# A change to a kernel

A Trainium2 kernel in raw Bass. Each change is traced through the code before it is run; then its result is given, and at the end why.

## The inputs

From the reference program:

~~~python
D_MODEL = 1024
BATCH = 1
SEQ = 1024
DEPTH = 1
DEC_BATCH = 8
DEC_SEQ = 1
PAST_LEN = 8192
PAGE_SIZE = 128
MIX_WIDTH = D_MODEL
ML_HEADS = 4
ML_WIDTH = MIX_WIDTH // 2
ML_DK = ML_WIDTH // ML_HEADS
ML_DV = ML_DK
ML_CHUNK = 128
CONV_WIDTH = 4
HG_HEADS = 4
HG_WIDTH = MIX_WIDTH - ML_WIDTH
HG_DK = HG_WIDTH // HG_HEADS
HG_DV = HG_DK
HG_CHUNK = 64
ML_COLS = 4 * ML_WIDTH + 2 * ML_HEADS
HG_COLS = 4 * HG_WIDTH
IN_COLS = ML_COLS + HG_COLS
N_GROUPS = 4
EXPERTS_PER_GROUP = 4
N_EXPERTS = N_GROUPS * EXPERTS_PER_GROUP
TOP_K_IN_GROUP = 2
EXPERT_FF = D_MODEL // 4
DEEPNORM_ALPHA = (2 * DEPTH) ** 0.25
DEEPNORM_BETA = (8 * DEPTH) ** -0.25
LN_EPS = 1e-5
RMS_EPS = 1e-6
kernel_name = "hymba_mlstm_hgrn2_hmoe_step"
F32 = jnp.float32
~~~

The reference program's inputs, by name, type and shape:

~~~text
x_prompt: float32 [1, 1024, 1024]
x_sample: float32 [8, 1, 1024]
state_conv: float32 [1, 8, 3, 1024]
state_ml_C: float32 [1, 8, 4, 128, 128]
state_ml_n: float32 [1, 8, 4, 128]
state_ml_m: float32 [1, 8, 4]
state_hg_S: float32 [1, 8, 4, 128, 128]
w_in: float32 [1, 1024, 4104]
b_in: float32 [1, 4104]
conv_w: float32 [1, 4, 1024]
conv_b: float32 [1, 1024]
ml_norm_g: float32 [1, 512]
hg_lower_bounds: float32 [1, 512]
hg_norm_g: float32 [1, 512]
w_out: float32 [1, 1024, 1024]
ln1_g: float32 [1, 1024]
ln1_b: float32 [1, 1024]
w_router_group: float32 [1, 1024, 4]
b_router_group: float32 [1, 4]
w_router_expert: float32 [1, 1024, 16]
b_router_expert: float32 [1, 16]
w_gate: float32 [1, 16, 1024, 256]
w_up: float32 [1, 16, 1024, 256]
w_down: float32 [1, 16, 256, 1024]
ln2_g: float32 [1, 1024]
ln2_b: float32 [1, 1024]
~~~

## The kernel

This version passes the check below. Parts that the changes do not touch are left out, as marked.

~~~python
from contextlib import ExitStack
import numpy as np
import concourse.bass as bass
from concourse import mybir
F32 = mybir.dt.float32
I32 = mybir.dt.int32
U32 = mybir.dt.uint32
U8 = mybir.dt.uint8
ALU = mybir.AluOpType
ACT = mybir.ActivationFunctionType
X = mybir.AxisListType.X
P = 128
D = 1024
Y_SHIFTED = 7
NP_, NS = 1024, 8
NT = NP_ + NS
KD = D // P
NCH = NP_ // P
H = 4
DV1 = P + 1
PIECE = NT // 3
HB = H * NS
LEVELS = [64, 32, 16, 8, 4, 2, 1]
NLEV = len(LEVELS)
# ... lines 25 to 30 stand in the diff
AFTER_SPREAD = (2, 3)
NE = NG * NJ
FF = 256
ROWS = 32
STREAMS = P // ROWS
LEAD = NE // STREAMS
STEPS = (2 * NT + NE * (ROWS - 1)) // ROWS // STREAMS
TILES = STREAMS * STEPS
assert TILES * ROWS > 2 * NT + NE * (ROWS - 1) - ROWS and STEPS % 2 == 0
ALPHA = 2 ** 0.25
LN_EPS, RMS_EPS = 1e-5, 1e-6
KSCALE = P ** -0.5
# ... lines 43 to 48 left out
def constants():
    i = np.arange(P)
    c = {
        "ident": np.eye(P),
# ... lines 53 to 78 left out
    masks.append(np.eye(P, dtype=bool))
# ... lines 80 to 86 left out
def _program(nc, t, ctx):
# ... lines 88 to 97 left out
    SC = sb("scratch", [P, 9728])
    R = sb("router", [P, 384])
    SM = sb("small", [P, SMALL])
    PS = ctx.enter_context(nc.psum_tensor("psum", [P, 8, 512], F32))
# ... lines 102 to 104 left out
    ident, ones = const("ident"), const("ones")
# ... lines 106 to 130 left out
    raw = [SC[:, 0:3 + NT], SC[:, 1036:1036 + 3 + NT]]
    cacc = SC[:, 2072:2072 + NP_]
    g3 = SC[:, 3100:3100 + NP_]
# ... lines 134 to 137 left out
    buf = lambda n: SC[:, n * 512:(n + 1) * 512].rearrange("p (h t) -> p h t", h=H)
    dmat, qd, kw, hbuf, sq = (buf(n) for n in range(5))
    vext = [SC[:, 2560 + n * 516:2560 + (n + 1) * 516].rearrange("p (h v) -> p h v", h=H) for n in range(2)]
    ogate = SC[:, 3592:4104].rearrange("p (h t) -> p h t", h=H)
    Cst = SC[:, 4104:4620].rearrange("p (h v) -> p h v", h=H)
    negM = SC[0:H, 4620:5644]
    gcol = SC[:, 5644:6412].rearrange("p (c r) -> p c r", c=NCH)
    bias = SC[:, 6656:7680]
# ... lines 146 to 148 left out
    zrow = SC[:, 4620:4876], SC[:, 4876:5132]
    xrows = [SC[:, 4608:5632], SC[:, 6656:7680]]
    xTt = SC[:, 5632:6656].rearrange("p (k t) -> p k t", k=KD)
    ln_gb = SC[:, 7680:9728].rearrange("p (g n) -> p g n", g=2)
# ... lines 153 to 161 left out
    XF = xT[:, :, :].rearrange("p k t -> p (k t)")
    C0 = XF[:, 0:4096].rearrange("p (e v) -> p e v", e=HB)
    S0 = W[:, 0].rearrange("p k n -> p (k n)").rearrange("p (e v) -> p e v", e=HB)
    states_early = [W[:, n].rearrange("p k n -> p (k n)").rearrange("p (e v) -> p e v", e=HB) for n in (1, 2)]
    tile32 = lambda at, n=0: SC[:, at + n * HB:at + (n + 1) * HB]
    squares, both_rstd = SC[:, 8832:8832 + 2 * HB], SC[:, 5696:5696 + 2 * HB]
    q_dots, decay_args = SC[:, 9216:9216 + 2 * HB], SC[:, 9280:9280 + 3 * HB]
# ... lines 169 to 180 left out
    dots_rows = [SC[:, 5132 + n * P:5260 + n * P] for n in range(2)]
    q_apart = [SC[:, 7680:8704], SC[:, 5632:6656]]
    v_piece = SC[:, 7168:8192].rearrange("p (b v) -> p b v", b=NS)
    v_dram = nc.dram_tensor("sample_v_rows", (2 * H, NS * P), F32).ap()
    by_hb = lambda ap: ap.rearrange("p (h b) -> p h b", h=H)
    x1_dram = nc.dram_tensor("x1_rows", (NT, D), F32).ap()
# ... lines 187 to 190 left out
    w_up = [w.rearrange("p (k f) -> p k f", k=KD) for w in (CF[:, 0:2048], CF[:, 2048:4096], GF[:, 2048:4096], XF[:, 6144:8192])]
    w_down = [w.rearrange("p (k n) -> p k n", k=2) for w in (CF[:, 4096:6144], CF[:, 6144:8192], QF[:, 0:2048], QF[:, 2048:4096])]
    lanes = [slice(q * ROWS, (q + 1) * ROWS) for q in range(STREAMS)]
    xg = [SC[:, n * D:(n + 1) * D] for n in range(2)]
    xgT = [SC[:, (2 + n) * D:(3 + n) * D].rearrange("p (k t) -> p k t", k=KD) for n in range(2)]
    ysb = [SC[:, (4 + n) * D:(5 + n) * D] for n in range(2)] + [XF[:, (4 + n) * D:(5 + n) * D] for n in range(2)]
    silu, hid = SC[:, 6144:6400], SC[:, 6400:6656]
    hidT = SC[:, 6656:6912].rearrange("p (k t) -> p k t", k=2)
    slots_sb = SC[:, 768:768 + P]
    y_slots = nc.dram_tensor("y_slots", (STEPS * P, D), F32).ap()
# ... lines 201 to 215 left out
    pos_i = route_tile(2 * NTT).bitcast(I32)
# ... lines 217 to 231 left out
    gexp, ghot, scr, leg, leg2 = (work(NTT, 4) for _ in range(5))
    hot = [work(NTT, 4) for _ in range(2)]
    ex = [work(NTT, NE) for _ in range(2)]
    slotp = work(NTT, NE)
    esum, upto, later_chunk = (work(NE, NTT) for _ in range(3))
    lead_rows = work(NTT, STREAMS)
    lead_step = work(STREAMS)
    le_m = work(NTT, 4, 4)
    n_e, nt_e, end_e, base_e = (work(NE) for _ in range(4))
    nt_i = work(NE).bitcast(I32)
    ends = work(NE)
    tile_col = work(1)
# ... lines 244 to 251 stand in the diff
    fsd, fshift = GF[:, 160:160 + NTT], GF[:, 176:176 + NTT]
    class Semaphores:
        pass
    s = Semaphores()
    def sem(name):
        return ctx.enter_context(nc.semaphore(name))
    s.consts_in = sem("consts_in")
    s.params_in = sem("params_in")
    s.x_in0 = sem("x_in0")
    s.x_in1 = sem("x_in1")
    s.x_in2 = sem("x_in2")
    s.x_in3 = sem("x_in3")
# ... lines 264 to 271 stand in the diff
    s.w_in3 = sem("w_in3")
    s.w_in4 = sem("w_in4")
    s.w_in5 = sem("w_in5")
    s.w_in6 = sem("w_in6")
    s.w_in7 = sem("w_in7")
    s.dve_step = sem("dve_step")
    s.act_step = sem("act_step")
    s.pool_step = sem("pool_step")
    s.projected = sem("projected")
    s.proj_read = sem("proj_read")
    s.gates_z = sem("gates_z")
    s.forget_ln = sem("forget_ln")
# ... lines 284 to 312 left out
    s.h_ready = sem("h_ready")
    s.h_sq = sem("h_sq")
    s.ssq_ready = sem("ssq_ready")
    s.rstd_ready = sem("rstd_ready")
    s.hn_ready = sem("hn_ready")
    s.c_ready = sem("c_ready")
    s.zs_proj = sem("zs_proj")
    s.zs_read = sem("zs_read")
    s.outputs = sem("outputs")
    s.masks_made = sem("masks_made")
    s.dots = sem("dots")
    s.num_rows = sem("num_rows")
# ... lines 325 to 331 stand in the diff
    s.esum_ready = sem("esum_ready")
    s.g_exp = sem("g_exp")
    s.gt_biased = sem("gt_biased")
    s.gt_exp = sem("gt_exp")
    s.gt_proj = sem("gt_proj")
    s.hgs_ready = sem("hgs_ready")
    s.hidT_ready = sem("hidT_ready")
    s.hid_ready = sem("hid_ready")
    s.hid_turned = sem("hid_turned")
    s.i_proj = sem("i_proj")
    s.i_ready = sem("i_ready")
# ... lines 343 to 373 left out
    s.route_exp = sem("route_exp")
    s.routed = sem("routed")
    s.s_upd = sem("s_upd")
    s.sgates_arg = sem("sgates_arg")
    s.sgates_exp = sem("sgates_exp")
    s.silu_ready = sem("silu_ready")
    s.slots = sem("slots")
    s.slots_part = s.gates_part
    s.slots_copied = s.gates_copied
    s.tile_column = s.forget_ln
    s.tile_row = s.gates_spread
    s.sq_in = sem("sq_in")
    s.sq_sum = sem("sq_sum")
    s.srstd = sem("srstd")
    s.state_in = sem("state_in")
    s.state_added = sem("state_added")
    s.experts_known = sem("experts_known")
    s.tiles_known = sem("tiles_known")
    s.gate_done = sem("gate_done")
    s.up_done = sem("up_done")
    s.w_gate_in = sem("w_gate_in")
    s.w_up_in = sem("w_up_in")
    s.w_down_in = sem("w_down_in")
    s.x1_ready = sem("x1_ready")
    s.x1_turned = sem("x1_turned")
    s.x1_turned_read = sem("x1_turned_read")
    s.x1_written = sem("x1_written")
    s.x_in = sem("x_in")
    s.xgT_ready = sem("xgT_ready")
    s.xg_in0 = sem("xg_in0")
    s.xg_in1 = sem("xg_in1")
# ... lines 405 to 411 stand in the diff
    s.yg_in0 = sem("yg_in0")
    s.yg_in1 = sem("yg_in1")
    s.yg_in2 = sem("yg_in2")
# ... lines 415 to 420 stand in the diff
    def out_dma(eng, dst, src):
        eng.dma_start(dst, src).then_inc(s.outputs, 16)
        outs[0] += 1
    def chain(eng, sem):
        n = [0]
        def link(ins):
            n[0] += 1
            ins.then_inc(sem, 1)
            eng.wait_ge(sem, n[0])
        return link
    def teller(eng):
        told = {}
        def tell(ins, sem):
            told[sem] = told.get(sem, 0) + 1
            ins.then_inc(sem, 1)
            eng.wait_ge(sem, told[sem])
# ... lines 437 to 444 left out
    mask_words = SC[:, 7680:7680 + (NLEV + 1) * P]
    sel = SC[:, 8704:8704 + H * P].rearrange("p (h m) -> p h m", h=H)
    wgt = SC[:, 4200:4200 + KD * 32].rearrange("p (k e) -> p k e", k=KD)
    gates_sum = SC[:, 1040:1040 + NT]
    hf_units = W[:, 0].rearrange("p k e -> p (k e)").rearrange("p (j k e) -> p j k e", j=4, k=KD)
    X_LOADS = [range(0, 1), range(1, 2), range(2, 4), range(4, 6), range(6, 8)]
    x_sems = [s.x_in0, s.x_in1, s.x_in2, s.x_in3, s.x_in4]
    w_units = t["w_in"][0].rearrange("p (j k e) -> p j k e", j=4, k=KD)
    ROW_ORDER = [NCH] + list(range(NCH))
    def x_rows(c):
        return P if c < NCH else NS
    def place(c):
        return ROW_ORDER.index(c)
    def xrow_of(c):
        return xrows[1] if c == NCH - 1 else xrows[0]
    def sync_rest(sp):
# ... lines 461 to 468 left out
        sp.dma_start(bias, t["b_row"][:, 1024:2048].partition_broadcast(P).rearrange("p a n -> p (a n)")).then_inc(s.bias2_in, 16)
        for kind, name in enumerate(("C0", "S0")):
            sp.dma_start(states_early[kind], t[name].rearrange("p h b v -> p (h b) v")).then_inc(s.state_in, 16)
# ... lines 472 to 482 left out
        def load_x(c):
            r = x_rows(c)
            sp.dma_start(xrow_of(c)[0:r], t["x"][c * P:c * P + r]).then_inc(s.x_last_in if c == NCH - 1 else s.x_in, 16)
        for n, c in enumerate(ROW_ORDER):
# ... lines 487 to 497 left out
            elif c == NCH:
                load_x(c)
                sp.wait_ge(s.mixS_ready, 2)
                out_dma(sp, t["out_n_s"].rearrange("p h b -> p (h b)"), n0)
# ... lines 502 to 504 left out
            if c == NCH - 1:
                sp.wait_ge(s.hgs_ready, NCH)
                out_dma(sp, t["out_S_p"], Sst)
# ... lines 508 to 511 left out
            r = x_rows(c)
# ... lines 513 to 515 left out
    def samples_product(pe, bank, groups):
        for k in range(KD):
            for j in range(4):
                half = slice(j % 2 * 256, j % 2 * 256 + 256)
                i = nc.tensor.matmul(PS[32 * j:32 * j + NS, bank, 0:256], xT[:, k, NP_:NT], w_slot(groups[j // 2])[:, k, half],
                                     start=(k == 0), stop=(k == KD - 1))
        i.then_inc(s.zs_proj, 1)
    def samples_turn(pe, count, quarters, bank):
        pe.wait_ge(s.zs_row, 4 * count)
        for half in range(2):
            i = nc.tensor.transpose(PS[:, bank, half * P:(half + 1) * P], quarters[:, half * P:(half + 1) * P], ident)
# ... lines 527 to 537 left out
        tell(nc.vector.tensor_copy(zs[:, e:e + 8].rearrange("p (j h) b -> p j h b", h=2), turned), s.zs_read)
    DOTS_BANK = [6, 7]
    turned_dots = lambda kind: PS[:, DOTS_BANK[kind], 128:256].rearrange("p (h r) -> p h r", h=H)[:, :, 0:NS]
    both_squares = PS[:, 7, 384:384 + 2 * HB]
    sums = [PS[:, 4, n * HB:(n + 1) * HB] for n in range(3)]
    def spread_q(kind):
        return q_apart[kind].rearrange("p (h r) -> p h r", h=H)[:, :, 0:(NS - 1) * 33 + 1:33]
    def samples_sums(pe, kind):
        pe.wait_ge(s.dots_in, kind + 1)
        if kind == 0:
            nc.tensor.matmul(PS[:, 4, 0:2 * HB], ones, q_dots, start=True, stop=True)
        else:
            nc.tensor.matmul(sums[2], ones, TH[0], start=True, stop=True)
    def samples_dots(pe, kind):
        pe.wait_ge(s.dots_in, kind + 1)
        pe.wait_ge(s.state_in, 32)
        for b in range(NS):
            for h in range(H):
                e = h * NS + b
                i = nc.tensor.matmul(PS[32 * h:32 * h + 32, DOTS_BANK[kind], 256:256 + P], q_apart[kind][:, e * 32:(e + 1) * 32],
                                     states_early[kind][:, e], start=(b == 0), stop=(b == NS - 1))
        i.then_inc(s.num_rows, 1)
    def turn_dots(pe, kind):
        pe.wait_ge(s.rows_copied, kind + 1)
        nc.tensor.transpose(PS[:, DOTS_BANK[kind], P:2 * P], dots_rows[kind], ident).then_inc(s.dots, 1)
    def samples_squares(pe):
        pe.wait_ge(s.sq_in, 2)
        nc.tensor.matmul(both_squares, ones, squares, start=True, stop=True).then_inc(s.sq_sum, 1)
    def samples_gates(dve, link, tell):
        v, hb = nc.vector, by_hb
        a, dd, dec, nm = T[7], T[8], T[9], T[10]
        li, lf, mb = gs[:, :, 0], gs[:, :, 1], gs[:, :, 2]
        link(v.tensor_tensor(hb(a), li, lf, ALU.subtract))
        link(v.tensor_tensor(hb(T[6]), hb(a), mb, ALU.max))
        link(v.tensor_tensor(dd, a, T[6], ALU.subtract))
        link(v.tensor_tensor(hb(dec), mb, hb(T[6]), ALU.subtract))
# ... lines 574 to 632 left out
    def tensor_rest(pe):
        mm = nc.tensor.matmul
# ... lines 635 to 637 left out
        def turn_x1(c):
            r = x_rows(c)
# ... lines 640 to 642 left out
            for k in range(KD):
                i = nc.tensor.transpose(PS[:, 4 + k // 4, (k % 4) * P:(k % 4) * P + r], xrow_of(c)[0:r, k * P:(k + 1) * P], ident[0:r, 0:r])
            i.then_inc(s.x1_turned, 1)
        def route(c):
            r = x_rows(c)
            pe.wait_ge(s.x1_turned_read, place(c) + 1)
            pe.wait_ge(s.mixer_in, 16 * 4)
            for k in range(KD):
                i = mm(PS[0:r, 5, 0:NG + NE], xTt[:, k, 0:r], w_r[:, k, :], start=(k == 0), stop=(k == KD - 1))
            i.then_inc(s.routed, 1)
        def turn_outputs(c):
            pe.wait_ge(s.on_ready, c + 1)
            for h in range(H):
                i = nc.tensor.transpose(hp(4, h), hmix[:, h], ident)
            i.then_inc(s.o_turned, 1)
        def project_in(c, part):
# ... lines 659 to 670 left out
            for k in range(4 * (part % 2), 4 * (part % 2) + 4):
                i = mm(PS[:, bank, :], xT[:, k, c * P:(c + 1) * P], w_slot(g)[:, k, :], start=(k == 0), stop=(k == KD - 1))
            if part % 2:
                i.then_inc((s.gt_proj, s.i_proj)[part // 2], 1)
        def project_out(c, part):
# ... lines 676 to 680 left out
            for e in range(4 * (part % 2), 4 * (part % 2) + 4):
                lhs = CC[:, e, tok] if e < 4 else Q[:, e - 4, tok]
                i = mm(PS[:, 6 + n, :], lhs, w_out[:, e, n * 512:(n + 1) * 512], start=(e == 0), stop=(e == 7))
            if part == 3:
                i.then_inc(s.mixed, 1)
        def project_out_samples():
            pe.wait_ge(s.mixS_ready, 2)
            pe.wait_ge(s.mixer_in, 16 * 4)
            for e in range(8):
                for j in range(4):
                    i = mm(PS[32 * j:32 * j + NS, 6, 0:256], mixS[:, e, :], w_out[:, e, j * 256:(j + 1) * 256], start=(e == 0), stop=(e == 7))
            i.then_inc(s.mixed, 1)
        for c in range(NCH):
            tok = slice(c * P, (c + 1) * P)
            for l in range(NLEV + 1):
# ... lines 696 to 705 left out
                for h in range(H):
                    if l < NLEV:
                        i = mm(hp(2 + n % 2, h), xl[:, h], xl[:, h], start=True, stop=True)
                    else:
                        i = mm(hp(2 + n % 2, h), K[:, h, tok], Q[:, h, tok], start=True, stop=True)
                i.then_inc(s.levels, 1)
                if l == 1 and c >= 2:
                    pe.wait_ge(s.hgs_ready, c)
                    route(ROW_ORDER[c - 2])
                if l == 3 and c >= 1:
                    turn_outputs(c - 1)
                if l == 5:
                    pe.wait_ge(s.kend_ready, c + 1)
                    pe.wait_ge(s.i_ready, c + 1)
                    for h in range(H):
                        i = nc.tensor.transpose(hp(0, h), kend[:, h], ident)
                    i.then_inc(s.kend_turned, 1)
                if l == (7 if c == 1 else 6) and c >= 1:
                    pe.wait_ge(s.o_turned_read, c)
                    pe.wait_ge(s.hgs_ready, c)
                    turn_x1(ROW_ORDER[c - 1])
# ... lines 727 to 753 left out
            for h in range(H):
                i = mm(hp(4, h), amat[:, h], ibuf[:, h], start=True, stop=(c == 0))
                if c >= 1:
                    i = mm(hp(4, h), qdec[:, h], Sst[:, h], start=False, stop=True)
            i.then_inc(s.o_num, 1)
            pe.wait_ge(s.kend_tm, c + 1)
            for h in range(H):
                i = mm(hp(5, h), kend[:, h], ibuf[:, h], start=True, stop=True)
# ... lines 762 to 764 left out
        for n in range(2):
            for e in range(H):
                mm(PS[:, 6 + n, :], CC[:, e, last], w_out[:, e, n * 512:(n + 1) * 512], start=(e == 0), stop=False)
        turn_outputs(NCH - 1)
        pe.wait_ge(s.o_turned_read, NCH)
        for n in range(2):
            for e in range(H, 2 * H):
                i = mm(PS[:, 6 + n, :], Q[:, e - H, last], w_out[:, e, n * 512:(n + 1) * 512], start=False, stop=(e == 7))
# ... lines 773 to 780 left out
        mm(PS[:, 6, 0:NTT * NE], const("before"), esum.rearrange("p e i -> p (e i)"), start=True, stop=True)
        mm(PS[:, 7, 0:NTT * NE], ones, esum.rearrange("p e i -> p (e i)"), start=True, stop=True).then_inc(s.ranked, 1)
        tensor_moe(pe)
    def scalar_rest(act, link, tell):
        A = nc.scalar.activation
        by_h = lambda ap: ap.rearrange("p (h t) -> p h t", h=H)
        def ln_scale(c):
            r = x_rows(c)
# ... lines 789 to 791 left out
        def x1_evacuate(c):
            r = x_rows(c)
            act.wait_ge(s.x1_turned, place(c) + 1)
            if place(c) >= 1:
                act.wait_ge(s.routed, place(c))
# ... lines 797 to 838 left out
        for c in range(NCH):
# ... lines 840 to 845 left out
            for l in range(2, NLEV + 2):
# ... lines 847 to 854 left out
                if l == (4 if c == 1 else 2) and c >= 1:
                    ln_scale(ROW_ORDER[c - 1])
# ... lines 857 to 865 left out
                if l == 8 and c >= 1:
                    x1_evacuate(ROW_ORDER[c - 1])
# ... lines 868 to 877 left out
    def pool_rest(pool, link, tell):
        g = nc.gpsimd
        def ln_gain(c):
            r = x_rows(c)
# ... lines 882 to 886 left out
        def ln_shift(c):
            r = x_rows(c)
            row = xrow_of(c)[0:r]
            tell(g.tensor_tensor(row, row, ln_gb[0:r, 1], ALU.add), s.x1_ready)
        def level_scale(n):
# ... lines 892 to 896 left out
            for half, src in ((0, K), (1, Q)):
                x = xlev[n % 2].rearrange("p h (n w b) -> p h n w b", w=2, b=b)[:, :, :, half]
                y = src[:, :, c * P:(c + 1) * P].rearrange("p h (n w b) -> p h n w b", w=2, b=b)[:, :, :, half]
# ... lines 900 to 902 left out
        for c in range(NCH):
            pool.wait_ge(s.kend_exp, c + 1)
            tell(g.tensor_tensor(kend, kend, K[:, :, c * P:(c + 1) * P], ALU.mult), s.kend_ready)
            for l in range(2, NLEV + 2):
                level_scale(NLEV * c + l)
                late = 1 if c == 1 else 0
                if l == 4 + late and c >= 1:
                    ln_gain(ROW_ORDER[c - 1])
                if l == 5 + late and c >= 1:
                    ln_shift(ROW_ORDER[c - 1])
        pool_moe(pool, link, tell)
    def vector_rest(dve, link, tell):
        v = nc.vector
        by_h = lambda ap: ap.rearrange("p (h t) -> p h t", h=H)
        link(v.memset(R[:, 180:360], 0.0))
        dve.wait_ge(s.h_turned, NCH)
        dve.wait_ge(s.masks_made, 1)
        def residual_sum(c):
            r = x_rows(c)
# ... lines 922 to 928 stand in the diff
                for n in range(2):
                    half = row[:, n * 512:(n + 1) * 512]
                    i = v.scalar_tensor_tensor(half, half, ALPHA, PS[:, 6 + n, :], ALU.mult, ALU.add)
            else:
                for j in range(4):
                    quarter = row[0:r, j * 256:(j + 1) * 256]
                    i = v.scalar_tensor_tensor(quarter, quarter, ALPHA, PS[32 * j:32 * j + r, 6, 0:256], ALU.mult, ALU.add)
            tell(i, s.residual)
            for n in range(2):
                i = v.bn_stats(stats[0:r, n], row[0:r, n * 512:(n + 1) * 512])
            link(i)
            tell(v.bn_aggr(mv[0:r], stats[0:r]), s.moments)
        def residual_norm(c):
            r = x_rows(c)
            row = xrow_of(c)[0:r]
            dve.wait_ge(s.lstd_ready, place(c) + 1)
            tell(v.tensor_scalar(row, row, mv[0:r, 0:1], lstd[0:r], ALU.subtract, ALU.mult), s.normed)
        def residual_norm_alone(c):
            row = xrow_of(c)
            link(v.scalar_tensor_tensor(row, row, mv[:, 0:1], ln_gb[:, 0], ALU.subtract, ALU.mult))
# ... lines 949 to 951 left out
        def logits(c):
            r = x_rows(c)
            dve.wait_ge(s.routed, place(c) + 1)
# ... lines 955 to 959 left out
        def level_arg(n):
# ... lines 961 to 969 left out
            v.tensor_tensor(xv[:, :, :, 0], ref, gv[:, :, :, 0], ALU.subtract)
            tell(v.tensor_tensor(xv[:, :, :, 1], gv[:, :, :, 1], ref, ALU.subtract), s.level_arg)
# ... lines 972 to 987 left out
        samples_columns(dve, tell, 1, 1)
        samples_keys(dve, link, tell)
        for c in range(NCH):
            tok = slice(c * P, (c + 1) * P)
            if c >= 1:
                state_update(c - 1)
            tell(v.tensor_tensor(kend, G[:, :, c * P + P - 1:(c + 1) * P].to_broadcast([P, H, P]), G[:, :, tok], ALU.subtract), s.kend_arg)
            link(v.memset(amat, 0.0))
            for l in range(2, NLEV + 2):
                level_arg(NLEV * c + l)
                keep_level(c, l - 2)
# ... lines 999 to 1005 stand in the diff
                    if l == 5:
                        samples_columns(dve, tell, 2, 5)
                    if l == 7:
                        samples_heads(dve, link, tell, 0)
                    if l == 8:
                        samples_heads(dve, link, tell, 1)
                        samples_gate(dve, link, 1)
                if c == 1 and l == 3:
                    samples_mix(dve, link, tell, 0)
                    samples_mix(dve, link, tell, 1)
                if l == 2 + 2 * late and c >= 1:
                    residual_sum(ROW_ORDER[c - 1])
                if l == 3:
                    if c >= 1:
                        outputs_gate(c - 1)
                    if c >= 2:
                        logits(ROW_ORDER[c - 2])
                if l == 4 + late and c >= 1:
                    residual_norm(ROW_ORDER[c - 1])
# ... lines 1025 to 1040 left out
        outputs_gate(NCH - 1)
        state_update(NCH - 1)
        residual_norm_alone(NCH - 2)
        logits(NCH - 3)
        residual_sum(NCH - 1)
        residual_norm_alone(NCH - 1)
        logits(NCH - 2)
        dve.wait_ge(s.mixed, NTT)
        link(v.memset(slots_sb, 0.0))
        link(v.memset(tile_new, 1.0))
        link(v.memset(later_chunk, 1.0))
        link(v.memset(later_chunk[:, :, 0], 0.0))
# ... lines 1053 to 1061 stand in the diff
                step(pair, i, False)
        with eng.Fori(2, STEPS // 2 - 1) as pair:
            for i in range(2):
                step(pair, i, False)
        for i in range(2):
            step(STEPS // 2 - 1, i, True)
    def tile_before(pair, i):
        return (pair, 0) if i == 1 else (pair - 1, 1)
    def is_first(pair, i=0):
        return isinstance(pair, int) and pair == 0 and i == 0
    early_outs = []
    def load_leaders(sp):
# ... lines 1074 to 1079 left out
    def sync_moe(sp):
# ... lines 1081 to 1083 left out
        def load_gate(q, expert, new):
            sp.dma_start(w_gate[q], wg[bass.ds(expert, 1)].rearrange("e p k f -> p (e k) f"), cond=new).then_inc(s.w_gate_in, 16)
        def load_up(q, expert, new):
            sp.dma_start(w_up[q], wu[bass.ds(expert, 1)].rearrange("e p k f -> p (e k) f"), cond=new).then_inc(s.w_up_in, 16)
        def load_down(q, expert, new):
            sp.dma_start(w_down[q], wd[bass.ds(expert, 1)].rearrange("e p k n -> p (e k) n"), cond=new).then_inc(s.w_down_in, 16)
        def experts_of(n):
            def words(w, top):
                row = step_loads[0:1, bass.ds((n * 2 + w) * STREAMS, STREAMS)]
# ... lines 1093 to 1102 left out
        def store_states(piece):
            kind, at = piece // H, 8 * piece % HB
            sp.wait_ge(s.state_added, 2 * piece + 2)
            out_dma(sp, (t["out_C_s"], t["out_S_s"])[kind].rearrange("p h b v -> p (h b) v")[:, at:at + 8], (C0, S0)[kind][:, at:at + 8])
        def store_y(n):
            sp.wait_ge(s.y_read, 2 * n + 2)
            sp.dma_start(y_slots[n * P:(n + 1) * P], ysb[n % YBUFS]).then_inc(y_out[n % YBUFS], 16)
# ... lines 1110 to 1130 left out
        def between(pair):
            if pair == 6:
                sp.dma_start(ln2_gb, t["ln2"].partition_broadcast(P)).then_inc(s.ln2_in, 16)
        for pair in range(STEPS // 2):
            between(pair)
            for i in range(2):
                step(pair, i, pair == STEPS // 2 - 1)
        store_y(STEPS - 1)
        early_outs.append(outs[0])
        for n, c in enumerate(ROW_ORDER):
            r = x_rows(c)
            if n < Y_SHIFTED:
# ... lines 1143 to 1149 stand in the diff
        pe.wait_ge(s.tile_column, 2)
        mm(PS[0:1, 5, 0:TILES], tile_col, ident[:, 0:TILES], start=True, stop=True).then_inc(s.tile_row, 1)
        pe.wait_ge(s.onehots, 1)
        for q in range(2 * NTT):
            half = 64 * (q % 2)
            i = mm(PS[half:half + 2 * STEPS, 6, 0:P], oh_hi[:, q].rearrange("p w n -> p (w n)"), oh_lo[:, q], start=(q < 2), stop=(q >= 2 * NTT - 2))
        i.then_inc(s.slots_part, 1)
        pe.wait_ge(s.slots_copied, AFTER_SPREAD[1] + 1)
        mm(PS[:, 6, P:P + 2 * STEPS], slots_sb, ident[:, 0:2 * STEPS], start=True, stop=False)
        mm(PS[:, 6, P:P + 2 * STEPS], slots_sb, ident[:, 64:64 + 2 * STEPS], start=False, stop=True).then_inc(s.slots, 1)
        def turn_x(pair, i):
            pe.wait_ge((s.xg_in0, s.xg_in1)[i], pair * 16 + 16)
            for k in range(KD):
                m = nc.tensor.transpose(PS[:, k // 4, (k % 4) * P:(k % 4 + 1) * P], xg[i][:, k:D:KD], ident)
            m.then_inc(s.xg_turned, 1)
        def down(pair, i):
# ... lines 1166 to 1172 left out
            for half in range(2):
                for k in range(2):
                    for q, lane in enumerate(lanes):
                        m = mm(PS[lane, 5 + half, :], hidT[:, k, lane], w_down[q][:, k, half * 512:(half + 1) * 512], start=(k == 0), stop=(k == 1))
            m.then_inc(s.down_done, 1)
        turn_x(0, 0)
        def turn_hid(n):
            pe.wait_ge(s.hid_ready, n + 1)
            for k in range(2):
                m = nc.tensor.transpose(PS[:, 4, k * P:(k + 1) * P], hid[:, k:FF:2], ident)
            m.then_inc(s.hid_turned, 1)
        def step(pair, i, last):
# ... lines 1185 to 1192 left out
            for k in range(KD):
                for q, lane in enumerate(lanes):
                    m = mm(PS[lane, 2, 0:FF], xgT[i][:, k, lane], w_gate[q][:, k], start=(k == 0), stop=(k == KD - 1))
            m.then_inc(s.gate_done, 1)
            if not is_first(pair, i):
                turn_hid(pair * 2 + (i - 1))
            if not (last and i == 1):
                turn_x(pair + i, 1 - i)
            if not is_first(pair, i):
                down(*tile_before(pair, i))
            pe.wait_ge(s.w_up_in, pair * 32 * STREAMS + (i + 1) * 16 * STREAMS)
            for k in range(KD):
                for q, lane in enumerate(lanes):
                    m = mm(PS[lane, 3, 0:FF], xgT[i][:, k, lane], w_up[q][:, k], start=(k == 0), stop=(k == KD - 1))
            m.then_inc(s.up_done, 1)
# ... lines 1208 to 1221 stand in the diff
        tell(A(gexp, gexp, ACT.Exp), s.route_exp)
        act.wait_ge(s.route_arg, 2)
        tell(A(e2, e2, ACT.Exp), s.route_exp)
        def x_half(pair, i):
            n = pair * 2 + i
            act.wait_ge(s.xg_turned, n + 1)
            if not is_first(pair):
                act.wait_ge(s.up_done, n - 1)
            A(xgT[i][:, 0:4], PS[:, 0, :].rearrange("p (k t) -> p k t", k=4), ACT.Copy).then_inc(s.xgT_ready, 1)
        def scale_x(n):
            if n == 0:
                act.wait_ge(s.tiles_known, 2)
            if n >= YBUFS:
                act.wait_ge(y_out[n % YBUFS], AFTER_FIRST + 16 * (n // YBUFS))
# ... lines 1236 to 1238 left out
        def step(pair, i, last):
            n = pair * 2 + i
            act.wait_ge(s.gate_done, n + 1)
            if not is_first(pair, i):
                act.wait_ge(s.hid_ready, n)
            A(silu, PS[:, 2, 0:FF], ACT.Silu).then_inc(s.silu_ready, 1)
            if not (last and i == 1):
                x_half(pair + i, 1 - i)
                scale_x(n + 1)
        for pair in range(STEPS // 2):
            for i in range(2):
                step(pair, i, pair == STEPS // 2 - 1)
# ... lines 1251 to 1257 stand in the diff
                link(A(fsd[0:r, c:c + 1], fsd[0:r, c:c + 1], ACT.Exp, scale=-0.5))
                act.wait_ge(s.y_centred, n + 1)
                tell(A(y, y, ACT.Copy, scale=fsd[0:r, c:c + 1]), s.lstd_ready)
            else:
                tell(A(fsd[0:r, c:c + 1], fsd[0:r, c:c + 1], ACT.Exp, scale=-0.5), s.lstd_ready)
    def pool_moe(pool, link, tell):
        g = nc.gpsimd
        pool.wait_ge(s.tiles_known, 1)
        pool.wait_ge(s.x1_written, 16 * NTT)
        pool.wait_ge(s.routed, NTT)
        pool.wait_ge(s.outputs, 16 * early_outs[0])
        for n in range(STEPS):
            if n >= 2:
                pool.wait_ge(s.xg_turned, n - 1)
                pool.wait_ge(s.x_scaled, n - 1)
            off = bass.IndirectOffsetOnAxis(slot_tok[:, n:n + 1].bitcast(U32), 0)
            g.indirect_dma_start(xg[n % 2], None, x1_dram, off).then_inc((s.xg_in0, s.xg_in1)[n % 2], 16)
        for n in range(YBUFS):
            pool.wait_ge(y_out[n], AFTER_FIRST + 16 * (STEPS // YBUFS))
        pool.wait_ge(s.outputs, 16 * early_outs[1])
# ... lines 1278 to 1291 stand in the diff
        v = nc.vector
        last4 = lambda ap: ap.unsqueeze(2).to_broadcast([P, NTT, 4])
        valid = const("valid")
        def first_hot(out, vals, top):
            link(v.tensor_tensor(scr, vals, last4(top), ALU.is_ge))
            link(v.tensor_tensor(scr, scr, const("first").unsqueeze(1).to_broadcast([P, NTT, 4]), ALU.mult))
            link(v.tensor_reduce(s2, scr, X, ALU.max))
            link(v.tensor_tensor(out, scr, last4(s2), ALU.is_equal))
        lg = LG[:, :, 0:NG]
        link(v.tensor_reduce(gmax, lg, X, ALU.max))
        tell(v.tensor_tensor(gexp, lg, last4(gmax), ALU.subtract), s.route_arg)
        first_hot(ghot, lg, gmax)
# ... lines 1304 to 1314 left out
        tell(v.tensor_tensor(e2, v2, v1, ALU.subtract), s.route_arg)
# ... lines 1316 to 1330 left out
        link(v.tensor_tensor(n_e, upto[:, :, NTT - 1], const("lead_rows"), ALU.subtract))
# ... lines 1332 to 1338 left out
        link(v.tensor_tensor(base_e, end_e, nt_e, ALU.subtract))
        link(v.scalar_tensor_tensor(base_e, base_e, float(ROWS), const("lead_rows"), ALU.mult, ALU.subtract))
        link(v.tensor_tensor(lead_step, const("lead_home"), base_e[:, 0:NE:LEAD], ALU.subtract))
# ... lines 1342 to 1354 left out
        link(v.tensor_copy(pos_i, pos))
        link(v.tensor_scalar(hi_i, pos_i, 5, None, ALU.arith_shift_right))
        link(v.tensor_scalar(lo_i, pos_i, ROWS - 1, None, ALU.bitwise_and))
# ... lines 1358 to 1369 left out
        link(v.tensor_tensor(home_off, const("home"), lo_f, ALU.subtract))
# ... lines 1371 to 1385 left out
        tell(v.tensor_copy(pos_i, pos), s.tiles_known)
# ... lines 1387 to 1392 left out
        def y_sum(n):
            dve.wait_ge(s.down_done, n + 1)
            dve.wait_ge(s.x_scaled, n + 1)
            for half in range(2):
                y = ysb[n % YBUFS][:, half * 512:(half + 1) * 512]
                v.tensor_tensor(y, y, PS[:, 5 + half, :], ALU.add).then_inc(s.y_read, 1)
# ... lines 1399 to 1420 left out
                y_sum(n - 1)
            dve.wait_ge(s.silu_ready, n + 1)
            dve.wait_ge(s.up_done, n + 1)
            v.scalar_tensor_tensor(hid, silu, slot_gate[:, n:n + 1], PS[:, 3, 0:FF], ALU.mult, ALU.mult).then_inc(s.hid_ready, 1)
            if n < 4 * H:
                update_state(n)
        for pair in range(STEPS // 2):
            for i in range(2):
                step(pair, i, pair == STEPS // 2 - 1)
        copy_hidT(STEPS // 2 - 1, 1)
        y_sum(STEPS - 1)
# ... lines 1432 to 1450 stand in the diff
    block = ctx.enter_context(nc.Block())
    @block.sync
    def _(sp):
        for n, ks in enumerate(X_LOADS):
            for k in ks:
                sp.dma_start(xT[:, k], t["xT"][:, k]).then_inc(x_sems[n], 16)
            if n == 0:
                sp.dma_start(hf_units[:, 0], w_units[:, 0]).then_inc(s.x_in0, 16)
                sp.dma_start(wgt, t["wg"]).then_inc(s.x_in0, 16)
        sp.dma_start(hf_units[:, 1:4], w_units[:, 1:4]).then_inc(s.w_in0, 16)
        sp.dma_start(cst[:, :], t["consts"]).then_inc(s.consts_in, 16)
        sp.dma_start(SC[:, 7680:9216], t["masks"]).then_inc(s.consts_in, 16)
        for g in range(1, 7):
# ... lines 1464 to 1472 left out
            if g == 2:
                sp.dma_start(bias, t["b_row"][:, 0:1024].partition_broadcast(P).rearrange("p a n -> p (a n)")).then_inc(s.bias_in, 16)
        sp.wait_ge(s.conv_done, 9)
        out_dma(sp, t["out_conv_p"], raw_p3)
        out_dma(sp, t["out_conv_s"][:, :, 0:2], sconv[:, :, 1:3])
        out_dma(sp, t["out_conv_s"][:, :, 2], raw_s)
        out_dma(sp, t["out_m_p"], mend[0:H, NCH:])
        sp.wait_ge(s.c_ready, NCH)
        out_dma(sp, t["out_C_p"], Cst)
        sp.wait_ge(s.sgates_arg, 1)
        out_dma(sp, t["out_m_s"].rearrange("h b -> (h b)").unsqueeze(0), T[21][0:1])
        sync_rest(sp)
    @block.tensor
    def _(pe):
        mm = nc.tensor.matmul
        def project(idx, lhs_of, m):
# ... lines 1489 to 1491 left out
            for k in range(KD):
                i = mm(PS[0:m, idx % 4, 0:PIECE], lhs_of(k), xT[:, k, n * PIECE:(n + 1) * PIECE],
                       start=(k == 0), stop=(k == KD - 1))
            i.then_inc(s.projected, 1)
        def gates_product(ks):
            for n in range(3):
                for k in ks:
                    j = k % 4
                    i = mm(PS[32 * j:32 * j + 32, 4 + n, 0:PIECE], wgt[:, k, :], xT[:, k, n * PIECE:(n + 1) * PIECE],
# ... lines 1501 to 1503 left out
        for load, ks in enumerate(X_LOADS):
            pe.wait_ge(x_sems[load], 48 if load == 0 else 16 * len(ks))
            for k in ks:
                for n in range(3):
                    i = mm(PS[:, n, 0:PIECE], hf_units[:, 0, k], xT[:, k, n * PIECE:(n + 1) * PIECE], start=(k == 0), stop=(k == KD - 1))
# ... lines 1509 to 1512 left out
        for u in range(1, 16):
# ... lines 1514 to 1516 left out
            if u == 4:
                pe.wait_ge(s.gate_rows, 2)
                for c in range(NCH):
                    i = nc.tensor.transpose(PS[:, 4 + c // 4, (c % 4) * 96:(c % 4 + 1) * 96],
                                            g3[0:96, c * P:(c + 1) * P], ident[0:96, 0:96])
                for h in range(H):
                    mm(PS[:, 6, h * 9:h * 9 + 9], sel[0:H, h, :], mend[0:H, :], start=True, stop=True)
                for h in range(H):
                    i = mm(PS[:, 6, 64 + h * 24:64 + (h + 1) * 24], sel[0:H, h, :], gs_rows[0:H, :], start=True, stop=True)
                i.then_inc(s.gates_spread, 1)
            for n in range(3):
                project(3 * u + n, lambda k: hf_units[:, j, k] if g == 0 else w_slot(g)[:, k, j * P:(j + 1) * P], P)
                if u == 1 and n == 0:
                    pe.wait_ge(s.consts_in, 32)
                    pe.wait_ge(s.gates_copied, 3)
                    for m in range(3):
                        i = mm(PS[0:64, 4 + m, 0:PIECE], const("fold"), gates_sum[:, m * PIECE:(m + 1) * PIECE], start=True, stop=True)
                    i.then_inc(s.gates_part, 1)
        def tokens_product(bank, g, c, sem):
            for k in range(KD):
                i = mm(PS[:, bank, :], xT[:, k, c * P:(c + 1) * P], w_slot(g)[:, k, :], start=(k == 0), stop=(k == KD - 1))
            i.then_inc(sem, 1)
        for c in range(NCH + 1):
            tok = slice(c * P, (c + 1) * P)
            if c < NCH:
# ... lines 1542 to 1548 left out
                for h in range(H):
                    i = mm(PS[:, 2, h * P:(h + 1) * P], sel[0:H, h, :], negM[:, tok], start=True, stop=True)
                i.then_inc(s.decay_b, 1)
                for h in range(H):
                    i = mm(PS[:, 3, h * P:(h + 1) * P], CC[:, 4 + h, tok], CC[:, h, tok], start=True, stop=True)
# ... lines 1554 to 1561 left out
                for h in range(H):
                    i = nc.tensor.transpose(PS[:, 6, h * P:(h + 1) * P], CC[:, 4 + h, tok], ident)
# ... lines 1564 to 1573 left out
            if c >= 1:
# ... lines 1575 to 1577 left out
                for h in range(H):
                    i = nc.tensor.transpose(PS[:, 2, h * P:(h + 1) * P], hbuf[:, h], ident)
                i.then_inc(s.h_turned, 1)
            if c < NCH:
# ... lines 1582 to 1586 left out
                for h in range(H):
                    out = PS[:, 4 + h // 2, (h % 2) * DV1:(h % 2 + 1) * DV1]
                    i = mm(out, dmat[:, h], vext[c % 2][:, h], start=True, stop=(c == 0))
                    if c >= 1:
                        i = mm(out, qd[:, h], Cst[:, h], start=False, stop=True)
                i.then_inc(s.num, 1)
                pe.wait_ge(s.kw_ready, c + 1)
                for h in range(H):
                    i = mm(PS[:, 6 + h // 2, (h % 2) * DV1:(h % 2 + 1) * DV1], kw[:, h], vext[c % 2][:, h], start=True, stop=True)
# ... lines 1596 to 1604 left out
        link, tell = chain(act, s.act_step), teller(act)
# ... lines 1606 to 1682 left out
        link, tell = chain(pool, s.pool_step), teller(pool)
# ... lines 1684 to 1695 left out
    def _(dve):
        link, tell = chain(dve, s.dve_step), teller(dve)
# ... lines 1698 to 1708 left out
        link(v.scalar_tensor_tensor(fr, fr, 0.0, lnr, ALU.min, ALU.subtract))
        link(v.tensor_tensor_scan(Frow, keep, fr[:, 0:NP_], 0.0, ALU.mult, ALU.add))
        link(v.tensor_tensor(g3[0:H], grow[0:H, 0:NP_], Frow, ALU.subtract))
# ... lines 1712 to 1716 left out
        link(v.scalar_tensor_tensor(lnr[:, 0:NP_], Frow, -1.0, keep, ALU.mult, ALU.subtract))
        link(v.tensor_copy(drop[:, 0:NCH], keep[:, P - 1:NP_:P]))
        link(v.tensor_tensor(by_chunk(cmx), by_chunk(g3[0:H]), drop[:, 0:NCH].unsqueeze(2).to_broadcast([H, NCH, P]), ALU.subtract))
# ... lines 1720 to 1722 left out
        for j in range(H):
            dve.wait_ge(s.hf_ln, j + 1)
            link(v.scalar_tensor_tensor(G[:, j], K[:, j], 0.0, G[:, j], ALU.min, ALU.subtract))
            tell(v.tensor_tensor(K[:, j], G[:, j], K[:, j], ALU.subtract), s.k_arg)
# ... lines 1727 to 1761 left out
        for c in range(NCH):
            tok = slice(c * P, (c + 1) * P)
            dve.wait_ge(s.decay_b, c + 1)
            for h in range(H):
                i = v.tensor_scalar(dmat[:, h], PS[:, 2, h * P:(h + 1) * P], gcol[:, c, h:h + 1], 0.0, ALU.add, ALU.min)
            tell(i, s.d_arg)
            tell(v.tensor_tensor(qd, heads(PS[:, 2, :]), mprev[:, :, c:c + 1].to_broadcast([P, H, P]), ALU.add), s.q_arg)
            dve.wait_ge(s.q_exp, c + 1)
            dve.wait_ge(s.qk_silu, 8)
            link(v.tensor_copy(dend, qd[:, :, P - 1]))
            tell(v.tensor_tensor(qd, qd, CC[:, 0:H, tok], ALU.mult), s.qd_ready)
            dve.wait_ge(s.scores, c + 1)
            dve.wait_ge(s.d_masked, c + 1)
# ... lines 1775 to 1781 stand in the diff
            dve.wait_ge(s.k_turned, c + 1)
            for h in range(H):
                i = v.tensor_scalar(kw[:, h], PS[:, 6, h * P:(h + 1) * P], gcol[:, c, 32 + h:33 + h], KSCALE, ALU.mult, ALU.mult)
            tell(i, s.kw_ready)
            dve.wait_ge(s.o_proj, c + 1)
            tell(v.tensor_tensor(ogate, heads(PS[:, 1, :]), heads(bias[:, 512:1024]), ALU.add), s.o_biased)
            dve.wait_ge(s.cupd, c + 1)
            for h in range(H):
                ps = PS[:, 6 + h // 2, (h % 2) * DV1:(h % 2 + 1) * DV1]
                if c == 0:
                    i = v.tensor_copy(Cst[:, h], ps)
                else:
# ... lines 1794 to 1811 left out
def layouts(i):
    a = {k: np.asarray(v) for k, v in i.items()}
    x = np.concatenate([a["x_prompt"].reshape(NP_, D), a["x_sample"].reshape(NS, D)])
    w, b = a["w_in"][0], a["b_in"][0]
    wg = np.zeros((D, 32), np.float32)
# ... lines 1817 to 1849 left out
_OUTS = {
    "y": (NT, D), "conv_p": (P, 8, 3), "C_p": (P, H, DV1), "m_p": (H, 1), "S_p": (P, H, P),
    "conv_s": (P, 8, 3, NS), "C_s": (P, H, NS, P), "n_s": (P, H, NS), "m_s": (H, NS), "S_s": (P, H, NS, P),
}
def kernel(**inputs):
# ... lines 1855 to 1867 left out
    return (
        o["y"][:NP_].reshape(1, NP_, D), o["y"][NP_:].reshape(NS, 1, D),
        o["conv_p"].transpose(2, 1, 0).reshape(1, 1, 3, D),
        o["C_p"][:, :, :P].transpose(1, 0, 2)[None, None], o["C_p"][:, :, P].T[None, None], o["m_p"].T[None], o["S_p"].transpose(1, 0, 2)[None, None],
        o["conv_s"].transpose(3, 2, 1, 0).reshape(1, NS, 3, D),
# ... lines 1873 to 1875 left out
~~~

## The check

Each version is built for the chip and then run in the instruction-level simulator with its race detector on. The run must end, and the outputs must be finite and agree with the reference within bounds. A version can fail by a data race, a semaphore race, a deadlock, NaN or inf, wrong values, a read of memory that it has not written, or a refusal by the build. The simulator fills memory that was never written with NaN and refuses most reads of bytes that still belong to an earlier tile.

## Change 1, to the kernel above

~~~diff
--- before.py
+++ after.py
@@ -25,6 +25,7 @@
 NTT = NCH + 1
 NG, NJ = 4, 4
 AFTER_FIRST = 16
+AFTER_X0 = 48
 HOME = 2048
 SPARE = 2 * HOME
 YBUFS = 4
@@ -244,8 +245,7 @@
     tile_e = work(TILES)[0:1]
     tile_new = work(TILES)[0:1]
     WFc = W[:, 1:3].rearrange("p s a b -> p (s a b)")
-    pairs = [XF[:, 2 * c * D:2 * (c + 1) * D] for c in range(4)] + [WFc[:, 2 * c * D:2 * (c + 1) * D] for c in range(4)] + [SC[:, 0:2 * D]]
-    pair_of = [p.rearrange("p (k n) -> p k n", k=2) for p in pairs]
+    y_rows = [XF[:, 2 * c * D:(2 * c + 1) * D] for c in range(4)] + [WFc[:, 2 * c * D:(2 * c + 1) * D] for c in range(4)] + [SC[:, 0:D]]
     ln2_gb = KF[:, 0:2048].rearrange("p (g n) -> p g n", g=2)
     fst = GF[:, 0:NTT * 12].rearrange("p (i g n) -> p i g n", i=NTT, g=2)
     fmv = GF[:, 128:128 + NTT * 2].rearrange("p (i n) -> p i n", n=2)
@@ -264,8 +264,8 @@
     s.x_in4 = sem("x_in4")
     s.gates_part = sem("gates_part")
     s.gates_copied = sem("gates_copied")
-    s.bias2_in = sem("bias2_in")
-    s.bias_in = sem("bias_in")
+    s.bias2_in = s.x_in1
+    s.bias_in = s.x_in0
     s.w_in0 = sem("w_in0")
     s.w_in1 = sem("w_in1")
     s.w_in2 = sem("w_in2")
@@ -325,7 +325,7 @@
     s.rows_copied = sem("rows_copied")
     s.v_rows_out = sem("v_rows_out")
     s.v_piece_in = sem("v_piece_in")
-    s.x_last_in = sem("x_last_in")
+    s.x_last_in = s.x_in2
     s.state_back = sem("state_back")
     s.dots_in = sem("dots_in")
     s.down_done = sem("down_done")
@@ -405,7 +405,6 @@
     s.xg_turned = sem("xg_turned")
     s.x_scaled = sem("x_scaled")
     s.y_centred = sem("y_centred")
-    s.y_summed = s.routed
     s.y_last = s.normed
     s.y_read = sem("y_read")
     s.y_ready = sem("y_ready")
@@ -415,6 +414,9 @@
     s.yg_in3 = sem("yg_in3")
     s.yg_in4 = sem("yg_in4")
     s.yg_in5 = sem("yg_in5")
+    s.yg_in6 = sem("yg_in6")
+    s.yg_in7 = sem("yg_in7")
+    s.yg_in8 = sem("yg_in8")
     s.zs_row = sem("zs_row")
     s.zs_turned = sem("zs_turned")
     outs = [0]
@@ -922,7 +924,7 @@
             row = xrow_of(c)
             dve.wait_ge(s.mixed, place(c) + 1)
             if c == NCH - 1:
-                dve.wait_ge(s.x_last_in, 16)
+                dve.wait_ge(s.x_last_in, 2 * AFTER_FIRST + 16)
             else:
                 dve.wait_ge(s.x_in, 16 * (place(c) + 1))
             if c < NCH:
@@ -999,7 +1001,7 @@
                 late = 1 if c == 1 else 0
                 if c == 0:
                     if l == 2:
-                        dve.wait_ge(s.bias2_in, 16)
+                        dve.wait_ge(s.bias2_in, AFTER_FIRST + 16)
                         samples_rows(dve, link, 2, 6, zrow[1])
                     if l == 4:
                         samples_gate(dve, link, 0)
@@ -1053,9 +1055,7 @@
         logits(NCH - 1)
         vector_moe(dve, link, tell)
     y_out = (s.w_in3, s.w_in4, s.w_in5, s.w_in6)
-    rows_in = (s.yg_in0, s.yg_in1, s.yg_in2, s.yg_in3, s.yg_in4, s.yg_in5)
-    pair_in = [rows_in[n % 6] for n in range(NTT)]
-    pair_there = [32 * (n // 6 + 1) for n in range(NTT)]
+    row_in = (s.yg_in0, s.yg_in1, s.yg_in2, s.yg_in3, s.yg_in4, s.yg_in5, s.yg_in6, s.yg_in7, s.yg_in8)
     def pairs_loop(eng, step):
         for pair in range(2):
             for i in range(2):
@@ -1143,7 +1143,7 @@
                 sp.wait_ge(s.y_ready, n + 1)
             else:
                 sp.wait_ge(s.y_last, NCH + n - Y_SHIFTED)
-            out_dma(sp, t["out_y"][c * P:c * P + r], pair_of[c][0:r, 0])
+            out_dma(sp, t["out_y"][c * P:c * P + r], y_rows[c][0:r])
         sp.wait_ge(s.outputs, 16 * outs[0])
     def tensor_moe(pe):
         mm = nc.tensor.matmul
@@ -1208,14 +1208,6 @@
         pairs_loop(pe, step)
         turn_hid(STEPS - 1)
         down(STEPS // 2 - 1, 1)
-        for n, c in list(enumerate(ROW_ORDER))[1:]:
-            pe.wait_ge(pair_in[n], pair_there[n])
-            if n >= 5:
-                pe.wait_ge(s.y_centred, n - 3)
-            for half in range(2):
-                for k in range(2):
-                    m = mm(PS[:, 2 * (n % 4) + half, :], ident, pair_of[c][:, k, half * 512:(half + 1) * 512], start=(k == 0), stop=(k == 1))
-            m.then_inc(s.y_summed, 1)
     def scalar_moe(act, link, tell):
         A = nc.scalar.activation
         act.wait_ge(s.route_arg, 1)
@@ -1251,7 +1243,7 @@
         nc.scalar.preload_act_table_set("natural_log_exp_and_others")
         for n, c in enumerate(ROW_ORDER):
             r = x_rows(c)
-            y = pair_of[c][0:r, 0]
+            y = y_rows[c][0:r]
             act.wait_ge(s.moments, NTT + n + 1)
             link(A(fsd[0:r, c:c + 1], fmv[0:r, c, 1:2], ACT.Ln, bias=ln_eps[0:r]))
             if n < Y_SHIFTED:
@@ -1278,14 +1270,16 @@
         pool.wait_ge(s.tiles_known, 3)
         for n, c in enumerate(ROW_ORDER):
             r = x_rows(c)
-            if n >= 6:
-                pool.wait_ge(pair_in[n], pair_there[n - 6])
-            for k in range(2):
-                off = bass.IndirectOffsetOnAxis(pos_i[0:r, k * NTT + c:k * NTT + c + 1].bitcast(U32), 0)
-                g.indirect_dma_start(pair_of[c][0:r, k], None, y_slots, off).then_inc(pair_in[n], 16)
+            off = bass.IndirectOffsetOnAxis(pos_i[0:r, c:c + 1].bitcast(U32), 0)
+            g.indirect_dma_start(y_rows[c][0:r], None, y_slots, off).then_inc(row_in[n], 16)
+        for n, c in enumerate(ROW_ORDER):
+            r = x_rows(c)
+            off = bass.IndirectOffsetOnAxis(pos_i[0:r, NTT + c:NTT + c + 1].bitcast(U32), 0)
+            pool.wait_ge(row_in[n], 16)
+            g.indirect_dma_start(y_rows[c][0:r], None, y_slots, off, compute_op=ALU.add).then_inc(row_in[n], 16)
         pool.wait_ge(s.ln2_in, AFTER_FIRST + 16)
         for n, c in enumerate(ROW_ORDER[:Y_SHIFTED]):
-            y = pair_of[c][0:x_rows(c), 0]
+            y = y_rows[c][0:x_rows(c)]
             pool.wait_ge(s.lstd_ready, NTT + n + 1)
             tell(g.tensor_tensor(y, y, ln2_gb[0:x_rows(c), 1], ALU.add), s.y_ready)
     def vector_moe(dve, link, tell):
@@ -1432,19 +1426,13 @@
         dve.wait_ge(s.ln2_in, AFTER_FIRST + 16)
         for n, c in enumerate(ROW_ORDER):
             r = x_rows(c)
-            y = pair_of[c][0:r, 0]
-            if n == 0:
-                summed = y
-                dve.wait_ge(pair_in[n], pair_there[n])
-                link(v.tensor_tensor(y, y, pair_of[c][0:r, 1], ALU.add))
-            else:
-                summed = PS[:, 2 * (n % 4):2 * (n % 4) + 2, :].rearrange("p a b -> p (a b)")
-                dve.wait_ge(s.y_summed, NTT + n)
+            y = y_rows[c][0:r]
+            dve.wait_ge(row_in[n], 32)
             for half in range(2):
-                i = v.bn_stats(fst[0:r, c, half], summed[:, half * 512:(half + 1) * 512])
+                i = v.bn_stats(fst[0:r, c, half], y[:, half * 512:(half + 1) * 512])
             link(i)
             tell(v.bn_aggr(fmv[0:r, c], fst[0:r, c]), s.moments)
-            tell(v.scalar_tensor_tensor(y, summed, fmv[0:r, c, 0:1], ln2_gb[0:r, 0], ALU.subtract, ALU.mult), s.y_centred)
+            tell(v.scalar_tensor_tensor(y, y, fmv[0:r, c, 0:1], ln2_gb[0:r, 0], ALU.subtract, ALU.mult), s.y_centred)
             if n >= Y_SHIFTED:
                 dve.wait_ge(s.lstd_ready, NTT + n + 1)
                 tell(v.scalar_tensor_tensor(y, y, fsd[0:r, c:c + 1], ln2_gb[0:r, 1], ALU.mult, ALU.add), s.y_last)
@@ -1775,7 +1763,7 @@
             tell(v.scalar_tensor_tensor(dmat, heads(PS[:, 3, :]), KSCALE, dmat, ALU.mult, ALU.mult), s.s_ready)
             dve.wait_ge(s.v_proj, c + 1)
             if c == 0:
-                dve.wait_ge(s.bias_in, 16)
+                dve.wait_ge(s.bias_in, AFTER_X0 + 16)
             if c == 2:
                 samples_gates(dve, link, tell)
             tell(v.tensor_tensor(vext[c % 2][:, :, 0:P], heads(PS[:, 0, :]), heads(bias[:, 0:512]), ALU.add), s.v_ready)
~~~

### Trace

1. The diff, hunk by hunk.
   - `AFTER_X0 = 48` is added.
   - `pairs`/`pair_of` become `y_rows`, nine views of D columns in XF, W slots 1 and 2, and SC.
   - `s.bias2_in`, `s.bias_in` and `s.x_last_in` become aliases of `s.x_in1`, `s.x_in0` and `s.x_in2`.
   - `s.y_summed` goes, and `yg_in6` to `yg_in8` are new.
   - The waits on `x_last_in`, `bias2_in` and `bias_in` get offsets of 32, 16 and 48.
   - `row_in` has nine semaphores in place of `pair_in`.
   - The output DMA and the ACT step read `y_rows`.
   - The PE loop that summed pairs in PSUM goes.
   - Pool gathers first rows, then gathers second rows with `compute_op=ALU.add`.
   - DVE reads y from SBUF.

2. Semaphore count: three names become aliases and three are new, so the number allocated is unchanged. `y_summed` was an alias already. `s.routed` still collects NTT = 9 logits increments, and `pool.wait_ge(s.routed, NTT)` needs 9. Its extra increments and their only waiter left together.

3. Addresses of `y_rows`. c=0 is XF 0:1024, c=1 is 2048:3072, c=2 is 4096:5120 and c=3 is 6144:7168. c=4 to 7 are the same offsets in W slots 1 and 2, and c=8 is SC 0:1024. Each is the first half of the old pair, so no new bytes are written. Do older users still hold XF, namely C0, `ysb[2]` and `w_up[3]`? Pool still waits on all four `y_out`, on `early_outs[1]` and on `tiles_known` 3 before the first gather. The old first-half gathers stood behind the same waits. The removed `n >= 6` wait protected only a shared semaphore, and there are now nine.

4. The accumulating gather. For n=0 (c=8, r=8), the first DMA takes `row_in[0]` to 16. Pool waits for 16 before issuing the add, which takes it to 32. DVE waits for 32. Only one DMA is in flight whenever a wait on that semaphore can pass. n=4 and n=8 have the same counts on their own semaphores. The Trainium skill's DMA page allows accumulation only from GpSimd and says to wait for the earlier access of the bytes. Both hold here: the queue is gpsimd and the full 16 is awaited. Both sides are F32, and the index is `pos_i` column c, then NTT+c, as before. Repeated source rows are harmless, because each destination row is named once.

5. DVE on the sum. `bn_stats` reads y in halves of 512, and `link(i)` waits on the second. `bn_aggr` is told and awaited, then y is rewritten in place from y, `fmv` and `ln2_gb`. Can the write overtake a statistics read? It cannot, since the link and the tell both precede it. All tensor inputs start at partition 0, so no quadrant mismatch arises. ACT still waits on `y_centred`, then Pool on `lstd_ready`, then SP on `y_ready`. For n of 7 and 8, DVE waits on `lstd_ready` and tells `y_last`. These counts have not moved. The PE's old `y_centred` wait guarded PSUM banks that are no longer used here.

6. `s.bias2_in = s.x_in1`. X_LOADS[1] is `range(1, 2)`, one DMA: 16. The bias2 DMA makes it 32, and DVE waits `AFTER_FIRST + 16` = 32. Could the bias2 increment meet the PE's wait for 16? It is issued in `sync_rest`, after `sp.wait_ge(s.conv_done, 9)` and `sp.wait_ge(s.c_ready, NCH)`. The mLSTM results follow the projections, which follow the PE's x waits, so this alias is ordered.

7. `s.x_last_in = s.x_in2`. X_LOADS[2] is `range(2, 4)`: 32. `load_x(NCH - 1)` adds 16 for 48, and DVE waits 2·16+16 = 48. The load is also in `sync_rest`, long after the PE's wait for 32. This closes.

8. `s.bias_in = s.x_in0`. For n=0 SP issues `xT[:, 0]`, `hf_units[:, 0]` and `wgt`, each adding 16 to `x_in0`: 48. The PE waits `48 if load == 0`. The bias DMA, issued under `if g == 2:`, adds a fourth 16, and DVE waits 64. That last value needs all four, so the DVE side is exact. Can the PE's wait for 48 be met by something else?

9. The order between the bias DMA and the PE's wait. From the first x load to `if g == 2`, the printed SP lines are DMA starts alone: X_LOADS, `hf_units[:, 1:4]`, `cst`, the masks, then the g loop. The first printed SP wait is `sp.wait_ge(s.conv_done, 9)`, after the loop. Lines 1464 to 1472 in the loop are left out. Nothing printed makes SP wait for the PE before g=2, and bias columns 6656:7680 show no earlier user that would call for one. Slots 1 and 2 of W would be free for g=1 and g=2.

10. What follows without that order. All four DMAs can be in flight on `x_in0`. With 16 from the bias and, for instance, 32 from `xT[:, 0]` and `hf_units`, the sum is 48 while `wgt` is incomplete. Partial engine counts can also mix to 48. The DMA page in the Trainium skill says completion is not FIFO per issuing engine, and that two DMAs in flight sharing a semaphore can let a wait pass early. It recommends one semaphore per in-flight slot. Issue order on SP therefore does not close the question. Before the change, the three DMAs of 48 were the only contributors.

11. Weighing. The output path closes: its riskiest new access, the accumulate into `y_rows`, is held by `pool.wait_ge(row_in[n], 16)`. Two aliases are ordered by waits on far later work. The `x_in0` alias is open on the printed lines, because a wait for 48 can be met by increments from a fourth DMA not ordered after it. A wait in the omitted loop lines would order it, so this stays uncertain. The forecast is a semaphore race at the PE's first wait.

Verdict before the run: it fails with a semaphore race (chance of passing: 42 in 100).

### Result

The version failed with a semaphore race.

~~~text
SemaphoreRace: SP (I-67) increments semaphore 102:x_in0 from 48 to 64 and is not ordered after PE (I-2756)'s wait for it >= 48, which can be met by SP (I-52) (incremented it to 16), SP (I-53) (incremented it to 32), SP (I-54) (incremented it to 48) and also by SP (I-53) (incremented it to 32), SP (I-54) (incremented it to 48) and this update: on hardware the wait may pass after either.
~~~

## Trying a fix

Steps 8 to 10 found this fault. SP I-52, I-53 and I-54 are the three starts that count to 48; I-67 is the bias DMA, 48 to 64. PE I-2756 waits for 48. `s.bias_in = s.x_in0` set it off; SP must follow PE's wait. A separate semaphore would give up the sharing.

~~~diff
--- before.py
+++ after.py
@@ -1460,4 +1460,5 @@
             sp.dma_start(w_slot(g), w_group[g]).then_inc(w_sem[g], 16)
             if g == 2:
+                sp.wait_ge(s.projected, 1)
                 sp.dma_start(bias, t["b_row"][:, 0:1024].partition_broadcast(P).rearrange("p a n -> p (a n)")).then_inc(s.bias_in, 16)
         sp.wait_ge(s.conv_done, 9)
~~~

PE raises `s.projected` only after its waits on the x loads, so the fourth increment of `x_in0` follows the wait for 48; DVE's 64 still counts all four. No semaphore is added. The new risk is a deadlock, if the first projection needed a load issued after the bias. Its printed operands, `hf_units` and `xT`, are issued earlier, so this is unlikely. A fault in the gather path could still show. Chance of passing: 84 in 100.

The patched version passed the check.

The run confirms that the added wait orders the bias DMA; the patched version was not run on a chip. It cures the fault and keeps all three aliases, but orders more than the fault needs: the bias and every later SP start stand behind the first `s.projected`, itself behind more than PE's first x wait. That this increment comes after all x loads was a guess at left-out lines 1509 to 1512. Following the PE's wait is not the only order that would do: an SP wait for `s.x_in0` to reach 48 before the bias DMA would place the fourth increment after the three that the PE's wait counts (not run).

## Why change 1 failed

The rule behind the message: an increment that a wait does not count must be ordered after that wait, or after the increments that it counts, or it can stand in for one of them. Before the change the three DMAs of the first load were the only contributors to `x_in0`, and the bias had its own semaphore.

A chip is exposed too. The DMA page says completion is not FIFO per issuing engine and describes shared counts filled by another DMA's early completions. The PE could then multiply x or weights not yet landed (not run).

The trace in hindsight. The forecast was right, by the real cause. Steps 8 to 10 decided it, and they hold. Step 9 rested on left-out loop lines and said so; the message settles that doubt, since nothing there ordered the bias DMA after the wait. The patched version keeps the aliases of steps 6 and 7, so its pass supports their closing. It also leaves the accumulating gathers of step 4 and the SBUF sums of step 5 untouched.

To carry over. When a DMA's semaphore is merged into an earlier load's, check not only the new waiter's total but that the added DMA's increment is ordered after every older, smaller wait on that semaphore, or after the increments which that wait counts; issue order on the same queue gives neither.
